# A change to a kernel

A Trainium2 kernel in Tile for eight cores. Each change is traced through the code before it is run; then its result is given, and at the end why.

## The inputs

From the reference program:

~~~python
D_MODEL = 1024
BATCH = 1
SEQ = 512
DEPTH = 2
LRU_WIDTH = D_MODEL
LRU_BLOCKS = 8
LRU_BLOCK = LRU_WIDTH // LRU_BLOCKS
CONV_WIDTH = 4
LRU_C = 8.0
FOX_HEADS = 16
FOX_HEAD_DIM = D_MODEL // FOX_HEADS
FOX_WIDTH = FOX_HEADS * FOX_HEAD_DIM
FOX_BLOCK = 128
MLSTM_HEADS = 8
MLSTM_HEAD_DIM = D_MODEL // MLSTM_HEADS
MLSTM_WIDTH = MLSTM_HEADS * MLSTM_HEAD_DIM
MLSTM_CHUNK = 64
N_BRANCHES = 3
PEER_HEADS = 8
PEER_TOPK = 16
N_KEYS = 128
N_EXPERTS = N_KEYS * N_KEYS
PEER_QDIM = 256
PEER_HALF = PEER_QDIM // 2
PEER_BLOCK = 64
NORM_EPS = 1e-6
IN_SIZES = (LRU_WIDTH, 3 * FOX_WIDTH, FOX_HEADS, 3 * MLSTM_WIDTH, 2 * MLSTM_HEADS, MLSTM_WIDTH, N_BRANCHES * D_MODEL)
IN_COLS = LRU_WIDTH + 3 * FOX_WIDTH + FOX_HEADS + 3 * MLSTM_WIDTH + 2 * MLSTM_HEADS + MLSTM_WIDTH + N_BRANCHES * D_MODEL
kernel_name = 'hybrid_rglru_fox_mlstm_peer'
~~~

The reference program's inputs, by name, type and shape, before any split over the cores:

~~~text
x: bfloat16 [1, 512, 1024]
norm1_w: bfloat16 [2, 1024]
w_in: bfloat16 [2, 1024, 11296]
lru_conv_w: bfloat16 [2, 4, 1024]
lru_conv_b: bfloat16 [2, 1024]
lru_wa: bfloat16 [2, 8, 128, 128]
lru_ba: bfloat16 [2, 1024]
lru_wx: bfloat16 [2, 8, 128, 128]
lru_bx: bfloat16 [2, 1024]
lru_lambda: bfloat16 [2, 1024]
fox_fgate_b: bfloat16 [2, 16]
mlstm_igate_b: bfloat16 [2, 8]
mlstm_fgate_b: bfloat16 [2, 8]
mlstm_norm_w: bfloat16 [2, 1024]
merge_gate_b: bfloat16 [2, 3072]
w_br_lru: bfloat16 [2, 1024, 1024]
w_br_fox: bfloat16 [2, 1024, 1024]
w_br_mlstm: bfloat16 [2, 1024, 1024]
w_out: bfloat16 [2, 1024, 1024]
norm2_w: bfloat16 [2, 1024]
peer_wq: bfloat16 [2, 1024, 2048]
peer_subkeys1: bfloat16 [2, 128, 128]
peer_subkeys2: bfloat16 [2, 128, 128]
peer_u: bfloat16 [2, 16384, 1024]
peer_v: bfloat16 [2, 16384, 1024]
final_norm_w: bfloat16 [1024]
~~~

## The kernel

This version passes the check below. Parts that the changes do not touch are left out, as marked.

~~~python
from contextlib import ExitStack
import concourse.bass as bass
from concourse import mybir
from concourse.kernels.custom_comms.mesh import tile_mesh_allgather_device, tile_mesh_alltoall_device
BF = mybir.dt.bfloat16
F16 = mybir.dt.float16
F32 = mybir.dt.float32
U32 = mybir.dt.uint32
ALU = mybir.AluOpType
AF = mybir.ActivationFunctionType
AX = mybir.AxisListType
G8 = [list(range(8))]
EPS = 1e-6
NEG = -3.0e38
C3 = ("core_a", "core_b", "hbm")
def input_shard_spec():
    return {
        "lru_conv_w": (None, None, C3),
        "lru_conv_b": (None, C3),
        "lru_wa": (None, C3, None, None),
        "lru_ba": (None, C3),
        "lru_wx": (None, C3, None, None),
# ... lines 23 to 31 left out
def kernel(tc, ins, outs):
    nc = tc.nc
    V, A, PE, GP, SP = nc.vector, nc.scalar, nc.tensor, nc.gpsimd, nc.sync
    pid = SP.partition_id()
    pidv = V.partition_id()
    NLE, EXPT, GELU = "natural_log_exp_and_others", "exp_and_others", "gelu_apprx_tanh_and_others"
    HF = [slice(0, 32), slice(32, 64)]
# ... lines 39 to 44 left out
    ):
        def mm_ps(name, dt=F32):
            return pp.tile([128, 512 if dt == F32 else 1024], dt, name=name, tag="mm")
        def sm_ps(name, dt=F32):
            return pp.tile([128, 512 if dt == F32 else 1024], dt, name=name, tag="sm")
        BUFS = {"E1": 3, "P": 2, "PT": 2, "Et": 2}
        def tl(name, shape, dt, tag):
            return ap_.tile(list(shape), dt, name=name, tag=tag, bufs=BUFS.get(tag, 1))
        def big(name, shape=(128, 8, 1024), dt=BF):
            return wp.tile(list(shape), dt, name=name, tag="big", bufs=5)
        def after(dma, inst):
            tc.add_manual_dep(dma.ins, inst.ins.name,
                              mybir.DependencyInfo(mybir.DependencyClass.Sync, mybir.DependencyReason.SCHED_ONLY),
                              reason="order")
        def preload(s):
            A.preload_act_table_set(s)
        preload(NLE)
        xin = big("xin", (128, 2, 4, 1024), BF)
        x_sb = xin[:, 0]
# ... lines 64 to 69 left out
        rows = cp.tile([128, 128], BF, name="rows")
# ... lines 71 to 73 left out
        SEG = dict(lru=0, fq=1024, fk=2048, fv=3072, mq=4112, mk=5136, mv=6160, mo=7200,
                   g0=8224, g1=9248, g2=10272)
        WO = {s: i * 128 for i, s in enumerate(("lru", "fq", "fk", "mq", "mk", "mo", "g0", "g1", "g2", "fv", "mv", "g"))}
        def load_win(l, split=False):
            wt = wp.tile([128, 8 * 1568], BF, name=f"win{l}", tag="win")
            wl = ins["w_in"][l].rearrange("(k p) c -> p k c", p=128)
            v = {s: wt[:, 8 * o:8 * o + 1024].rearrange("p (k c) -> p k c", k=8) for s, o in WO.items()}
            vv = wt[:, 8 * WO["fv"]:8 * WO["fv"] + 2048].rearrange("p (k c) -> p k c", k=8)
            v["v"] = vv
            v["fv"], v["mv"] = vv[:, :, 0:128], vv[:, :, 128:256]
            wax = wt[:, 8 * 1536:8 * 1536 + 256].rearrange("p (a c) -> p a c", a=2)
            wgl = cp.tile([128, 8, 32], BF, name=f"wgl{l}", tag="wgl")
            def ld(s):
                return SP.dma_start(out=v[s], in_=wl[:, :, bass.ds(SEG[s] + pid * 128, 128)])
            SP.dma_start(out=wgl[:, :, 0:16], in_=wl[:, :, 4096:4112])
            SP.dma_start(out=wgl[:, :, 16:32], in_=wl[:, :, 7184:7200])
            wg = v["g"]
            V.memset(wg, 0.0)
            for c, off in ((0, bass.ds(2 * pidv, 1)), (32, bass.ds(1 + 2 * pidv, 1)),
                           (64, bass.ds(24 + pidv, 1)), (96, bass.ds(16 + pidv, 1))):
                V.tensor_copy(wg[:, :, c:c + 1], wgl[:, :, off])
            ld("lru")
            ld("fq")
            SP.dma_start(out=wax[:, 0, :], in_=ins["lru_wa"][l, 0])
            SP.dma_start(out=wax[:, 1, :], in_=ins["lru_wx"][l, 0])
            v["wa"], v["wx"] = wax[:, 0, :], wax[:, 1, :]
            segs = ("fk", "fv", "mv", "mq", "mk", "mo", "g0", "g1", "g2") if l else ("fk", "mo", "fv", "mv", "g0", "mq", "mk", "g1", "g2")
            def rest(ss, m=None):
                for s in ss:
                    d = ld(s)
                    if m is not None:
                        after(d, m)
            if split:
                rest(segs[:3])
                return v, lambda m: rest(segs[3:], m)
            rest(segs)
            return v
        w_cur = load_win(0)
        for q, (r, src) in enumerate((
# ... lines 113 to 117 left out
                (54, ins["lru_lambda"][:, :]), (56, ins["mlstm_norm_w"][:, :]))):
            (A if q % 2 == 0 else GP).dma_start(out=rows[r:r + src.shape[0], :], in_=src)
        gbb = cp.tile([128, 2], BF, name="gbb")
        V.memset(gbb[:], 0.0)
# ... lines 122 to 124 left out
        identh = cp.tile([128, 128], F16, name="identh")
        identb = cp.tile([128, 128], BF, name="identb")
# ... lines 127 to 130 left out
        onesb = cp.tile([128, 128], BF, name="onesb")
        V.memset(onesb[:], 1.0)
        maskb = cp.tile([128, 128], F16, name="maskb")
# ... lines 134 to 136 left out
        mask01 = cp.tile([128, 128], F16, name="mask01")
# ... lines 138 to 140 left out
        iota = cp.tile([128, 128], F16, name="iota")
# ... lines 142 to 147 left out
        sel2 = cp.tile([128, 8, 8, 16], F16, name="sel2")
        GP.tensor_copy(sel2[0:64], sel[0:64, 0:8])
        GP.tensor_copy(sel2[64:128], sel[64:128, 8:16])
        self_ = cp.tile([128, 3, 128], F32, name="selrows")
# ... lines 152 to 156 left out
        selcol = cp.tile([128, 2], F32, name="selcol")
# ... lines 158 to 161 left out
        one11 = cp.tile([128, 1], F32, name="one11")
        V.memset(one11[:], 1.0)
        epsc = cp.tile([128, 1], F32, name="epsc")
        V.memset(epsc[:], EPS)
        tiny = cp.tile([128, 1], F32, name="tiny")
        V.memset(tiny[:], 1e-37)
        ones256 = onesb[:, 0:1].broadcast_to([128, 256])
        PTV = (0, 2, 3)
        def bass_pair(t, base):
            return [t[:, base:base + 128], t[:, base + 256:base + 384]]
        ssq = cp.tile([128, 12], F32, name="ssq")
        junk = tl("junk", [128, 2, 1024], BF, "D4")
        def stat(i):
            if i % 2 == 0:
                A.activation(junk[:, 0, :], x_sb[:, i, :], AF.Square, accum_out=ssq[:, i:i + 1])
            else:
                V.tensor_tensor_reduce(junk[:, 1, :], x_sb[:, i, :], x_sb[:, i, :], 1.0, 0.0, ALU.mult, ALU.add,
                                       ssq[:, i:i + 1])
        def scale(i):
            A.activation(ssq[:, 4 + i:5 + i], ssq[:, i:i + 1], AF.Ln, bias=epsc[:], scale=1.0 / 1024)
            A.activation(ssq[:, 8 + i:9 + i], ssq[:, 4 + i:5 + i], AF.Exp, scale=-0.5)
            V.tensor_scalar(xs[:, i, :], x_sb[:, i, :], ssq[:, 8 + i:9 + i], None, ALU.mult)
        stat(0)
        stat(1)
        scale(0)
        stat(2)
        stat(3)
        for i in range(1, 4):
            scale(i)
        cps = sm_ps("cps", BF)
        PE.transpose(cps[:, 0:128], rows[:], identb[:])
        cols = cp.tile([128, 128], F32, name="cols")
        V.tensor_copy(cols[:], cps[:, 0:128])
        n1 = lambda l: cols[:, 8 * l:8 * l + 8]
        n2 = lambda l: cols[:, 16 + 8 * l:24 + 8 * l]
        nf = cols[:, 32:40]
        cw = lambda l, k: cols[:, 40 + 4 * l + k:41 + 4 * l + k]
        cvec = lambda j, l: cols[:, 48 + 2 * j + l:49 + 2 * j + l]
        xnT = tl("xnT0", [128, 8, 512], F16, "xnT")
        tps = [(mm_ps if k % 2 == 0 else sm_ps)("tp", F16) for k in range(8)]
        for i in range(4):
            for k in range(8):
                PE.transpose(tps[k][:, i * 128:(i + 1) * 128], xs[:, i, k * 128:(k + 1) * 128], identh[:])
        for k in range(8):
            if k % 2 == 0:
                V.tensor_scalar(xnT[:, k, :], tps[k][:, 0:512], n1(0)[:, k:k + 1], None, ALU.mult)
            else:
                A.activation(xnT[:, k, :], tps[k][:, 0:512], AF.Copy, scale=n1(0)[:, k:k + 1])
        gb = cp.tile([128, 2], F32, name="gb")
        A.copy(gb[:], gbb[:])
        half = cp.tile([128, 16], F32, name="half")
        V.tensor_scalar(half[:, 0:4], cols[:, 50:54], 0.5, None, ALU.mult)
        V.tensor_scalar(half[:, 4:10], cols[:, 58:64], 0.5, None, ALU.mult)
        V.tensor_scalar(half[:, 10:12], cols[:, 56:58], 0.5, None, ALU.mult)
        hba = lambda l: half[:, l:l + 1]
        hbx = lambda l: half[:, 2 + l:3 + l]
        hgb = lambda l, b: half[:, 4 + 3 * l + b:5 + 3 * l + b]
        hnw = lambda l: half[:, 10 + l:11 + l]
        lamt = cp.tile([128, 12], F32, name="lamt")
        lam = cols[:, 54:56]
        A.activation(lamt[:, 0:2], lam, AF.Abs)
        A.activation(lamt[:, 2:4], lamt[:, 0:2], AF.Exp, scale=-1.0)
        A.activation(lamt[:, 4:6], lamt[:, 2:4], AF.Ln, bias=one11[:])
        V.tensor_scalar(lamt[:, 6:8], lam, -1.0, 0.0, ALU.mult, ALU.max)
        V.tensor_tensor(lamt[:, 8:10], lamt[:, 4:6], lamt[:, 6:8], ALU.add)
        kk = cp.tile([128, 4], F32, name="kk")
        V.tensor_scalar(kk[:, 0:2], lamt[:, 8:10], 4.0, None, ALU.mult)
        V.tensor_scalar(kk[:, 2:4], lamt[:, 8:10], -4.0, None, ALU.mult)
        tsel = cp.tile([128, 16], F32, name="tsel")
        V.tensor_reduce(tsel[:], sel[:, :, :, 0], axis=AX.X, op=ALU.add)
        tselh = cp.tile([128, 16], F16, name="tselh")
        V.tensor_copy(tselh[:], tsel[:])
        hmask = cp.tile([128, 8], F32, name="hmask")
        V.tensor_reduce(hmask[:], sel[:, :, :, 0].rearrange("p t h -> p h t"), axis=AX.X, op=ALU.add)
        xT = cp.tile([128, 8, 64], F32, name="xT")
        def own_x():
            xop = sm_ps("xop", BF)
            for k in range(8):
                PE.transpose(xop[:, k * 64:(k + 1) * 64], xo[:, k * 128:(k + 1) * 128], identb[0:64, 0:64])
            V.tensor_copy(xT[:].rearrange("p k t -> p (k t)"), xop[:, 0:512])
        class Rms:
            def __init__(self, wcol, out, sl=slice(0, 64)):
                self.wcol, self.out, self.sl, self.n = wcol, out, sl, sl.stop - sl.start
            def pre(self, ks=slice(0, 8)):
                n, sl = self.n, self.sl
                if ks.start == 0:
                    self.sq = tl("sq", [128, 8, 64], BF, "mhh")
                    self.xw = tl("xw", [128, 8, 64], F32, "mh")
                A.activation(self.sq[:, ks, 0:n], xT[:, ks, sl], AF.Square)
                V.tensor_tensor(self.xw[:, ks, 0:n], xT[:, ks, sl],
                                self.wcol[:, ks].unsqueeze(2).broadcast_to([128, ks.stop - ks.start, n]), ALU.mult)
            def mm(self):
                n = self.n
                ps = sm_ps("rms")
                for k in range(8):
                    PE.matmul(ps[:, 0:n], lhsT=onesb[:], rhs=self.sq[:, k, 0:n], start=(k == 0), stop=(k == 7))
                rs = tl("rs", [128, 2, 64], F32, "rs")
                A.activation(rs[:, 0, 0:n], ps[:, 0:n], AF.Ln, bias=epsc[:], scale=1.0 / 1024)
                A.activation(rs[:, 1, 0:n], rs[:, 0, 0:n], AF.Exp, scale=-0.5)
                V.tensor_tensor(self.out, self.xw[:, :, 0:n], rs[:, 1:2, 0:n].broadcast_to([128, 8, n]), ALU.mult)
        UT = wp.tile([128, 16, 8, 128], BF, name="UT")
        def load_u(l, i):
            return SP.dma_start(out=UT[:, i].rearrange("p k e -> p (k e)"),
                                in_=ins["peer_u"][l][i * 128:(i + 1) * 128, :])
        class Ustream:
            def __init__(self, end):
                self.i, self.end = 0, end
            def go(self, n):
                for _ in range(n):
                    i = self.i
                    if i >= self.end:
                        return
                    utp = mm_ps("utp", BF)
                    for k in range(8):
                        PE.transpose(utp[:, k * 128:(k + 1) * 128], UT[:, i, k, :], identb[:])
                    (V.tensor_copy if i % 2 == 0 else A.copy)(UT[:, i].rearrange("p k e -> p (k e)"), utp[:])
                    self.i += 1
        class Mixer:
            def __init__(self, l, w, xnT):
                self.l, self.w, self.xnT = l, w, xnT
                self.first = None
                self.scr = big(f"scr{l}", (128, 4096), F32)
                self.grow = self.scr[:, 0:2048].rearrange("p (j t) -> p j t", j=4)
                self.gz = self.grow[:, 1, :]
                self.lr = self.grow
                self.negc = self.scr[:, 2048:3072].rearrange("p (j t) -> p j t", j=2)
                self.Mb = self.scr[:, 3072:3584]
                self.og = self.scr[:, 3584:4096]
                self.zp = tl("zp", [128, 515], F32, "zp")
                V.memset(self.zp[:, 0:3], 0.0)
                self.lrx = tl("lrx", [128, 512], F32, "lrx")
                self.fqT = tl("fqT", [128, 512], F16, "fqT")
                self.fkT = tl("fkT", [128, 512], F16, "fkT")
                self.mqT = tl("mqT", [128, 512], F16, "mqT")
                self.mkT = tl("mkT", [128, 512], F16, "mkT")
                self.vx = tl("vx", [128, 4, 257], F16, "vx")
                V.memset(self.vx[:, :, 256:257], 1.0)
                self.xc = tl("xc", [128, 512], F32, "xc")
                self.xch = tl("xch", [128, 512], F16, "E1")
                self.yb = tl("yb", [128, 4, 128], F16, "E1")
                self.snd = tl("snd", [128, 8, 6, 64], F16, "A8")
                self.fst = tl("fst", [128, 4, 3, 2], F32, "fst")
                self.ss = tl("ss", [128, 2, 512], F32, "D4")
                self.col = tl("col", [128, 4, 5], F32, "col")
                self.Em = tl("Em", [128, 1280], F16, "C4")
                self.mst = tl("mst", [128, 4, 12], F32, "mst")
                self.mh = None
                self.mr = tl("mr", [128, 8], F32, "mr")
                self.mhh = None
                self.P, self.PT, self.sp, self.rp = {}, {}, {}, {}
            def proj(self, seg, h):
                ps = mm_ps("proj")
                for k in range(8):
                    m = PE.matmul(ps[:, 0:256], lhsT=self.w[seg][:, k, :], rhs=self.xnT[:, k, 256 * h:256 * h + 256],
                                  start=(k == 0), stop=(k == 7))
                    if h == 1 and self.first is None:
                        self.first = m
                return ps[:, 0:256]
            def hs(self, h):
                return slice(256 * h, 256 * h + 256)
            def p_lru(self, h):
                A.copy(self.zp[:, 3 + 256 * h:259 + 256 * h], self.proj("lru", h))
            def p_g(self, h):
                A.activation(self.gz[:, self.hs(h)], self.proj("g", h), AF.Identity, bias=gb[:, self.l:self.l + 1])
            def p_fq(self, h):
                A.activation(self.fqT[:, self.hs(h)], self.proj("fq", h), AF.Copy, scale=0.125)
            def p_fk(self, h):
                V.tensor_copy(self.fkT[:, self.hs(h)], self.proj("fk", h))
            def p_mq(self, h):
                A.activation(self.mqT[:, self.hs(h)], self.proj("mq", h), AF.Copy, scale=128.0 ** -0.5)
            def p_mk(self, h):
                V.tensor_copy(self.mkT[:, self.hs(h)], self.proj("mk", h))
            def p_v(self, i):
                vps = mm_ps("vps")
                for k in range(8):
                    PE.matmul(vps[:, 0:256], lhsT=self.xnT[:, k, i * 128:(i + 1) * 128], rhs=self.w["v"][:, k, :],
                              start=(k == 0), stop=(k == 7))
                V.tensor_copy(self.vx[:, i, 0:256], vps[:, 0:256])
            def slot(self, s, h):
                return self.snd[:, :, s, HF[h]]
            def tok(self, apx):
                return apx.rearrange("p (r j) -> p r j", r=8)
            def p_gate(self, b, h):
                A.activation(self.slot(3 + b, h), self.tok(self.proj(f"g{b}", h)), AF.Identity, bias=hgb(self.l, b), scale=0.5)
            def p_og(self, h):
                og = self.og[:, self.hs(h)]
                A.activation(og, self.proj("mo", h), AF.Tanh, scale=0.5)
                V.tensor_scalar(og, og, 1.0, hnw(self.l), ALU.add, ALU.mult)
            def g_chain(self, h):
                g, hs = self.grow, self.hs(h)
                gz = self.gz[:, hs]
                t = self.og[:, hs]
                A.activation(t, gz, AF.Abs)
                A.activation(t, t, AF.Exp, scale=-1.0)
                A.activation(t, t, AF.Ln, bias=one11[:])
                V.scalar_tensor_tensor(t, gz, 0.0, t, ALU.min, ALU.subtract)
                V.tensor_tensor_scan(g[:, 3, hs], ones256, t, 0.0 if h == 0 else g[:, 3, 255:256], ALU.mult, ALU.add)
            def g_fix(self, h):
                hs = self.hs(h)
                V.tensor_copy(self.grow[96:97, 3, hs], self.gz[96:97, hs])
            def conv(self, h):
                l, zp, hs = self.l, self.zp, self.hs(h)
                xc = self.xc[:, hs]
                o = 256 * h
                V.tensor_scalar(xc, zp[:, 3 + o:259 + o], cw(l, 3), cvec(0, l), ALU.mult, ALU.add)
                for k in range(3):
                    V.scalar_tensor_tensor(xc, zp[:, k + o:k + o + 256], cw(l, k), xc, ALU.mult, ALU.add)
            def lru_gates(self, h):
                hs = self.hs(h)
                A.copy(self.xch[:, hs], self.xc[:, hs])
                rp = self.rp[h] = mm_ps("rp")
                PE.matmul(rp[:, 0:256], lhsT=self.w["wa"], rhs=self.xch[:, hs], start=True, stop=True)
                PE.matmul(rp[:, 256:512], lhsT=self.w["wx"], rhs=self.xch[:, hs], start=True, stop=True)
            def lru_act(self, h):
                l, hs, lr, rp = self.l, self.hs(h), self.lr, self.rp[h]
                t3, l0, l1, l2 = self.lrx[:, hs], lr[:, 0, hs], lr[:, 1, hs], lr[:, 2, hs]
                A.activation(l0, rp[:, 0:256], AF.Tanh, bias=hba(l), scale=0.5)
                A.activation(l1, rp[:, 256:512], AF.Tanh, bias=hbx(l), scale=0.5)
                A.activation(l2, l0, AF.Exp, bias=kk[:, 2 + l:3 + l], scale=kk[:, 2 + l:3 + l])
                A.activation(l0, l0, AF.Tanh, bias=kk[:, l:l + 1], scale=kk[:, l:l + 1])
                V.tensor_tensor(t3, l2, l2, ALU.mult)
                V.scalar_tensor_tensor(t3, t3, 1.0, l0, ALU.add, ALU.mult)
                V.scalar_tensor_tensor(l1, l1, 1.0, self.xc[:, hs], ALU.add, ALU.mult)
            def lru_end(self, h):
                hs, lr, t3 = self.hs(h), self.lr, self.lrx[:, self.hs(h)]
                A.activation(t3, t3, AF.Ln, bias=tiny[:])
                A.activation(t3, t3, AF.Exp, scale=0.5)
                V.scalar_tensor_tensor(lr[:, 1, hs], lr[:, 1, hs], 0.5, t3, ALU.mult, ALU.mult)
                V.tensor_tensor_scan(lr[:, 0, hs], lr[:, 2, hs], lr[:, 1, hs], 0.0 if h == 0 else lr[:, 0, 255:256],
                                     ALU.mult, ALU.add)
            def lru_out(self, h):
                A.copy(self.slot(0, h), self.tok(self.lr[:, 0, self.hs(h)]))
            def m_eps(self, h):
                hs = self.hs(h)
                eps_ = sm_ps("eps_")
                PE.matmul(eps_[:, 0:256], lhsT=self_[:, 2, :], rhs=self.grow[:, 3, hs], start=True, stop=True)
                V.tensor_tensor_scan(self.Mb[:, hs], ones256, eps_[:, 0:256], 0.0 if h == 0 else self.Mb[:, 255:256],
                                     ALU.mult, ALU.max)
            def m_col(self, h):
                colp = sm_ps("colp")
                for jj in range(2):
                    j = 2 * h + jj
                    PE.matmul(colp[:, 4 * jj:4 * jj + 2], lhsT=self.grow[:, 3, j * 128:(j + 1) * 128], rhs=selcol[:],
                              start=True, stop=True)
                    PE.matmul(colp[:, 4 * jj + 2:4 * jj + 3], lhsT=self.Mb[0:1, j * 128:(j + 1) * 128], rhs=one11[0:1, :],
                              start=True, stop=True)
                c = self.col[:, 2 * h:2 * h + 2, :]
                V.tensor_copy(c[:, :, 0:3], colp[:, 0:8].rearrange("p (j x) -> p j x", j=2)[:, :, 0:3])
                V.tensor_tensor(c[:, :, 3], c[:, :, 1], c[:, :, 2], ALU.add)
                A.activation(c[:, :, 4], c[:, :, 3], AF.Exp, scale=-1.0)
            EB = {0: [(0, [(0, 0, 0), (1, 1, 256)], 384)],
                  1: [(384, [(0, 2, 0), (1, 2, 256)], 512), (896, [(2, 2, 0), (3, 3, 256)], 384)]}
            def epos(self, j, i):
                for base, blks, _ in self.EB[i // 2]:
                    for jj, q0, o in blks:
                        if jj == j:
                            return base + o + (i - q0) * 128
            def m_sp(self, h):
                for gi, (base, blks, n) in enumerate(self.EB[h]):
                    sp = self.sp[gi] = sm_ps("sp")
                    for j, q0, o in blks:
                        w = (2 * h + 2 - q0) * 128
                        PE.matmul(sp[:, o:o + w], lhsT=self.mkT[:, j * 128:(j + 1) * 128],
                                  rhs=self.mqT[:, q0 * 128:q0 * 128 + w], start=True, stop=True)
            def m_E(self, h):
                for gi, (base, blks, n) in enumerate(self.EB[h]):
# ... lines 428 to 432 left out
                    E = self.Em[:, base:base + n]
# ... lines 434 to 458 left out
            def m_ln(self, h):
                mst, mh, mr = self.mst, self.mh, self.mr
                A.activation(mr[:, 2 * h:2 * h + 2], mst[:, 2 * h:2 * h + 2, 9], AF.Ln, bias=epsc[:])
                A.activation(mr[:, 4 + 2 * h:6 + 2 * h], mr[:, 2 * h:2 * h + 2], AF.Exp, scale=-0.5)
                if self.mhh is None:
                    self.mhh = tl("mhh", [128, 4, 128], F16, "mhh")
                for i in (2 * h, 2 * h + 1):
                    V.tensor_scalar(self.mhh[:, i, :], mh[:, i, :], mst[:, i, 8:9], mr[:, 4 + i:5 + i],
                                    ALU.subtract, ALU.mult)
            def m_out(self, h):
                mtp = sm_ps("mtp", F16)
                for i in range(2):
                    PE.transpose(mtp[:, i * 128:(i + 1) * 128], self.mhh[:, 2 * h + i, :], identh[:])
                V.tensor_tensor(self.slot(2, h), self.tok(mtp[:, 0:256]), self.tok(self.og[:, self.hs(h)]), ALU.mult)
            def f_negc(self, h):
                hs = self.hs(h)
                ncp = sm_ps("ncp")
                for x in range(2):
                    PE.matmul(ncp[:, 256 * x:256 * x + 256], lhsT=self_[:, x, :], rhs=self.grow[:, 3, hs], start=True, stop=True)
                A.copy(self.negc[:, :, hs], ncp[:].rearrange("p (x t) -> p x t", x=2))
            def f_S(self, qt):
                n = (qt + 1) * 128
                fst = self.fst[:, qt]
                for x in range(2):
                    S = mm_ps("S")
                    hp = slice(64 * x, 64 * x + 64)
                    PE.matmul(S[:, 0:n], lhsT=self.fqT[hp, qt * 128:n], rhs=self.fkT[hp, 0:n], start=True, stop=False)
                    PE.matmul(S[:, n - 128:n], lhsT=identh[:], rhs=maskb[:], start=False, stop=True)
                    V.tensor_tensor_reduce(self.ss[:, x, 0:n], S[:, 0:n], self.negc[:, x, 0:n], 1.0, NEG, ALU.add, ALU.max,
                                           fst[:, 0, x:x + 1])
                V.tensor_scalar(fst[:, 1, :], fst[:, 0, :], -1.0, None, ALU.mult)
            def f_E(self, qt):
                n = (qt + 1) * 128
                fst = self.fst[:, qt]
                P = self.P[qt] = tl("P", [128, 2, 512], F16, "P")
                for x in range(2):
                    A.activation(P[:, x, 0:n], self.ss[:, x, 0:n], AF.Exp, bias=fst[:, 1, x:x + 1],
                                 accum_out=fst[:, 2, x:x + 1])
                V.reciprocal(fst[:, 0, :], fst[:, 2, :])
            def f_T(self, qt):
                n = (qt + 1) * 128
                ptp = sm_ps("ptp", F16)
                for x in range(2):
                    for j in range(qt + 1):
                        PE.transpose(ptp[:, x * n + j * 128:x * n + (j + 1) * 128], self.P[qt][:, x, j * 128:(j + 1) * 128],
                                     identh[:])
                PT = self.PT[qt] = tl("PT", [128, 1024], F16, "PT")
                (V.tensor_copy if qt in PTV else A.copy)(PT[:, 0:2 * n], ptp[:, 0:2 * n])
            def f_O(self, qt):
                n = (qt + 1) * 128
                op = sm_ps("op")
                for x in range(2):
                    for j in range(qt + 1):
                        PE.matmul(op[:, 64 * x:64 * x + 64], lhsT=self.PT[qt][:, x * n + j * 128:x * n + (j + 1) * 128],
                                  rhs=self.vx[:, j, 64 * x:64 * x + 64], start=(j == 0), stop=(j == qt))
                V.tensor_tensor(self.yb[:, qt, :].rearrange("p (x d) -> p x d", x=2),
                                op[:, 0:128].rearrange("p (x d) -> p x d", x=2),
                                self.fst[:, qt, 0, :].unsqueeze(2).broadcast_to([128, 2, 64]), ALU.mult)
            def f_Y(self, qt):
                ytp = sm_ps("ytp", F16)
                PE.transpose(ytp[:, 0:128], self.yb[:, qt, :], identh[:])
                r0 = 4 * (qt % 2)
                V.tensor_copy(self.snd[:, r0:r0 + 4, 1, HF[qt // 2]], ytp[:, 0:128].rearrange("p (r j) -> p r j", r=4))
            def whole(self, us):
                seq(self, us, """g0 lru0 g1 lru1 gch0 conv0 fq0 gch1 conv1 fk0 fix0 fix1 mq0 mk0 lrug0 eps0 negc0 lrug1
                    EXPT lact0 og0 v0 v1 S0 col0 lact1 og1 sp0 NLE E0 eps1 negc1 S1 mE0 fq1 T0 E1 lend0 fk1 nps0 O0 T1
                    mq1 lend1 Y0 mk1 col1 O1 ln0 v2 S2 sp1 Y1 v3 E2 mout0 lout0 S3 mE1 gate00 gate01 T2 E3 lout1
                    gate10 nps1 O2 gate11 T3 gate20 Y2 ln1 O3 gate21 u Y3 mout1""")
            def part1(self, us, hook1, hook2):
                seq(self, us, "g0 lru0 fq0")
                hook1()
                seq(self, us, "gch0 conv0 fk0 v0")
                hook2()
                seq(self, us, """fix0 v1 lrug0 eps0 negc0 mq0 EXPT lact0 og0 mk0 S0 col0 sp0 E0 gate00 S1 mE0 gate10 T0
                    E1 gate20 nps0""")
            def part2(self, us):
                seq(self, us, """g1 lru1 NLE gch1 O0 T1 fq1 conv1 fk1 fix1 lend0 Y0 O1 mq1 mk1 eps1 negc1 ln0 lrug1 Y1
                    v2 EXPT lact1 og1 NLE v3 mout0 lout0 S2 col1 sp1 u E2 S3 mE1 gate01 T2 E3 lend1 gate11 nps1 O2 T3
                    gate21 Y2 ln1 lout1 u O3 Y3 mout1""")
        def seq(m, us, text):
            names = dict(g=m.p_g, lru=m.p_lru, fq=m.p_fq, fk=m.p_fk, mq=m.p_mq, mk=m.p_mk, v=m.p_v, og=m.p_og,
                         gch=m.g_chain, fix=m.g_fix, conv=m.conv, lrug=m.lru_gates, lact=m.lru_act, lend=m.lru_end,
                         lout=m.lru_out, eps=m.m_eps, col=m.m_col, sp=m.m_sp, mE=m.m_E, nps=m.m_nps, ln=m.m_ln,
                         mout=m.m_out, negc=m.f_negc, S=m.f_S, E=m.f_E, T=m.f_T, O=m.f_O, Y=m.f_Y)
            for t in text.split():
                if t in ("EXPT", "NLE"):
                    preload(EXPT if t == "EXPT" else NLE)
                elif t == "u":
                    us.go(1)
                elif t.startswith("gate"):
                    m.p_gate(int(t[4]), int(t[5]))
                else:
                    names[t[:-1]](int(t[-1]))
        class Vphase:
            def __init__(self, l, act, wrc, vt):
                self.l, self.act, self.wrc, self.vt = l, act, wrc, vt
            def coef(self, hh):
                for i4 in range(4):
                    s4 = slice(4 * i4, 4 * i4 + 4)
                    wv_ = self.wrc[hh][:, :, s4, :].rearrange("p r i t -> p i r t")
                    V.tensor_tensor(wv_, self.act[:].rearrange("p i (r t) -> p i r t", r=8)[:, s4, :, HF[hh]],
                                    wv_, ALU.mult)
                self.ysn = tl("ysn", [128, 8, 8, 32], F16, "D4")
            def k(self, hh, k):
                vp = mm_ps("vp")
                for i in range(16):
                    m = PE.matmul(vp[:, 0:256], lhsT=self.vt[i // 8][:, i % 8, k * 128:(k + 1) * 128],
                              rhs=self.wrc[hh][:, :, i, :], start=(i == 0), stop=(i == 15))
                (V.tensor_copy if k % 2 == 0 else A.copy)(
                    self.ysn[:, :, k, :], vp[:, 0:256].rearrange("p (r t) -> p r t", r=8))
                return m
            def send(self):
                self.yrc = tl("yrc", [128, 8, 8, 32], F16, "C4")
                tile_mesh_alltoall_device(tc, self.yrc[:].rearrange("p r k t -> p r (k t)"),
                                          self.ysn[:].rearrange("p r k t -> p r (k t)"), replica_groups=G8)
            def red(self, hh):
                yp = sm_ps("yp")
                for r in range(8):
                    PE.matmul(yp[:, 0:256], lhsT=identh[:], rhs=self.yrc[:, r].rearrange("p k t -> p (k t)"),
                              start=(r == 0), stop=(r == 7))
                V.tensor_tensor(xT[:, :, HF[hh]], xT[:, :, HF[hh]],
                                yp[:, 0:256].rearrange("p (k t) -> p k t", k=8), ALU.add)
        def final_half(hh, rms, fT):
            ob = tl("ob", [32, 1024], BF, "Et")
            fp = sm_ps("fp", BF)
            for k in range(8):
                PE.transpose(fp[0:32, k * 128:(k + 1) * 128], fT[:, k, :], identb[:])
            V.tensor_copy(ob[:, 0:512], fp[0:32, 0:512])
            A.copy(ob[:, 512:1024], fp[0:32, 512:1024])
            og_ = big(f"og{hh}", (32, 8, 1024))
            tile_mesh_allgather_device(tc, og_[:], ob[:], "R p f -> S p R f", replica_groups=G8)
            SP.dma_start(out=outs[0][0, 256 * hh:256 * hh + 256, :].rearrange("(r t) d -> t r d", r=8), in_=og_[:])
        own_x()
        def load_merge(l, dep):
            wbr = []
            for nme in ("w_br_lru", "w_br_fox", "w_br_mlstm", "w_out"):
                t = big(f"{nme}_{l}")
                for q in range(4):
                    d = SP.dma_start(out=t[:, 2 * q:2 * q + 2, :],
                                     in_=ins[nme][l].rearrange("(k p) c -> p k c", p=128)[:, 2 * q:2 * q + 2, :])
                    if dep is not None:
                        after(d, dep)
                wbr.append(t)
            return wbr[:3], wbr[3]
        def load_sub(l):
            t = tl("subn", [128, 2, 128], BF, "subn")
            SP.dma_start(out=t[:, 0, :], in_=ins["peer_subkeys1"][l])
            SP.dma_start(out=t[:, 1, :], in_=ins["peer_subkeys2"][l])
            return t
        mix = Mixer(0, w_cur, xnT)
        us_next = Ustream(12)
        for l in range(2):
            w = w_cur
            us = us_next
            if l == 0:
                wbr, wo = load_merge(0, None)
                subn = load_sub(0)
                for i in range(12):
                    load_u(0, i)
                mix.whole(us)
            else:
                subn = load_sub(1)
                mix.part2(us)
                wbr, wo = load_merge(1, mix.first)
            rcvb = big(f"rcv{l}", (128, 4096), F32)
            rcv = rcvb[:, 0:1536].bitcast(F16).rearrange("p (r s t) -> p r s t", r=8, s=6)
            tile_mesh_alltoall_device(tc, rcv.rearrange("p r s t -> p r (s t)"),
                                      mix.snd[:].rearrange("p r s t -> p r (s t)"), replica_groups=G8)
            subT = tl("subT", [128, 2, 128], BF, "subT")
            sbp = sm_ps("sbp", BF)
            for j in range(2):
                PE.transpose(sbp[:, j * 128:(j + 1) * 128], subn[:, j, :], identb[:])
            V.tensor_copy(subT[:].rearrange("p j n -> p (j n)"), sbp[:, 0:256])
            wq = [wp.tile([128, 8, 1024], BF, name=f"wq0_{l}", tag="win"), big(f"wq1_{l}")]
            us.go(8)
            preload(EXPT)
            A.activation(rcv[:, :, 3:6, :], rcv[:, :, 3:6, :], AF.Tanh)
            preload(NLE)
            mT = tl("mT", [128, 8, 64], F16, "mT")
            macc = rcvb[:, 1536:3072].rearrange("p (b j t) -> p b j t", b=3, j=8)
            for b in range(3):
                mp = mm_ps("mp")
                for j in range(8):
                    for k in range(8):
                        m = PE.matmul(mp[:, j * 64:(j + 1) * 64], lhsT=wbr[b][:, k, j * 128:(j + 1) * 128],
                                      rhs=rcv[:, k, b, :], start=(k == 0), stop=(k == 7))
                        if b == 0 and j == 0 and k == 0:
                            for hf in range(2):
                                for q in range(4):
                                    after(SP.dma_start(out=wq[hf][:, 2 * q:2 * q + 2, :],
                                                       in_=ins["peer_wq"][l].rearrange("(k p) c -> p k c", p=128)[
                                                           :, 2 * q:2 * q + 2, hf * 1024:(hf + 1) * 1024]), m)
                        if k == 7 and j % 4 == 3 and b == 2:
                            js = slice(j - 3, j + 1)
                            V.scalar_tensor_tensor(macc[:, b, js], rcv[:, js, 3 + b, :], 1.0,
                                                   mp[:, (j - 3) * 64:(j + 1) * 64].rearrange("p (j t) -> p j t", j=4),
                                                   ALU.add, ALU.mult)
                            V.tensor_tensor(mT[:, js], macc[:, 0, js], macc[:, 2, js], ALU.add)
                if b < 2:
                    V.scalar_tensor_tensor(macc[:, b], rcv[:, :, 3 + b, :], 1.0, mp[:].rearrange("p (j t) -> p j t", j=8),
                                           ALU.add, ALU.mult)
                if b == 1:
                    V.tensor_tensor(macc[:, 0], macc[:, 0], macc[:, 1], ALU.add)
            us.go(2)
            hown = tl("hown", [128, 8, 64], F16, "hown")
            r2 = Rms(n2(l), hown[:])
            xps = [mm_ps("xp"), mm_ps("xp")]
            for jh in range(2):
                xp = xps[jh]
                ks = slice(4 * jh, 4 * jh + 4)
                for j in range(4):
                    for k in range(8):
                        PE.matmul(xp[:, j * 64:(j + 1) * 64], lhsT=wo[:, k, (4 * jh + j) * 128:(4 * jh + j + 1) * 128],
                                  rhs=mT[:, k, :], start=(k == 0), stop=(k == 7))
                xk = xT[:, ks].rearrange("p k t -> p (k t)")
                V.scalar_tensor_tensor(xk, xp[:, 0:256], 0.5, xk, ALU.mult, ALU.add)
                r2.pre(ks)
            us.go(1)
            r2.mm()
            us.go(16)
            hnT = tl(f"hnT{l}", [128, 8, 512], F16, "xnT")
            tile_mesh_allgather_device(tc, hnT[:].rearrange("p k (r t) -> p k r t", r=8), hown[:],
                                       "R p k t -> S p k R t", replica_groups=G8)
            qT = tl("qT", [128, 2, 4, 16, 8], F16, "zp")
            qps = [sm_ps("qp"), sm_ps("qp")]
            for hw in range(2):
                for hf in range(2):
                    for h in range(4 * hw, 4 * hw + 4):
                        c = (h % 4) * 256 + hf * 128
                        for k in range(8):
                            PE.matmul(qps[hf][:, h * 64:(h + 1) * 64], lhsT=wq[hw][:, k, c:c + 128],
                                      rhs=hown[:, k, :], start=(k == 0), stop=(k == 7))
            sps = [sm_ps("s1p"), sm_ps("s2p")]
            for hf in range(2):
                (V.tensor_copy if hf == 0 else A.copy)(
                    qT[:, hf], qps[hf][:].rearrange("p (h t T) -> p T t h", h=8, T=4))
            for hf in range(2):
# ... lines 696 to 702 left out
            wsnb = big(f"wsn{l}", (128, 2, 8, 16, 8, 4), F16)
            v1 = tl("v1", [128, 4, 16], F32, "v1")
            v2 = tl("v2", [128, 4, 16], F32, "v2")
            i1 = tl("i1", [128, 4, 16], U32, "i1")
            for T in range(4):
# ... lines 708 to 710 left out
                tr2 = tl("tr2", [128, 128], F32, "fqT")
                V.max(v1[:, T, 0:8], s1)
                V.match_replace(tr1[:], v1[:, T, 0:8], s1, NEG)
                V.max(v1[:, T, 8:16], tr1[:])
                V.max_index(i1[:, T, 0:8], v1[:, T, 0:8], s1)
                V.max_index(i1[:, T, 8:16], v1[:, T, 8:16], tr1[:])
                V.max(v2[:, T, 0:8], s2)
                V.match_replace(tr2[:], v2[:, T, 0:8], s2, NEG)
                V.max(v2[:, T, 8:16], tr2[:])
            cand = tl("cand", [128, 4, 100], F32, "vx")
            V.tensor_tensor(cand[:, :, 0:64].rearrange("p T (a b) -> p T a b", a=4),
                            v1[:, :, 0:4].unsqueeze(3).broadcast_to([128, 4, 4, 16]),
                            v2[:].unsqueeze(2).broadcast_to([128, 4, 4, 16]), ALU.add)
            V.tensor_tensor(cand[:, :, 64:100].rearrange("p T (a b) -> p T a b", a=12),
                            v1[:, :, 4:16].unsqueeze(3).broadcast_to([128, 4, 12, 3]),
                            v2[:, :, 0:3].unsqueeze(2).broadcast_to([128, 4, 12, 3]), ALU.add)
            ct = tl("ct", [128, 4, 16], F32, "ct")
            for T in range(4):
# ... lines 729 to 735 left out
            V.tensor_tensor(sm[:, 0], ct[:], b16(ct[:, :, 0:1]), ALU.subtract)
            V.tensor_tensor(sm[:, 2], v1[:], b16(v1[:, :, 0:1]), ALU.subtract)
            V.scalar_tensor_tensor(z[:, 2, :], v1[:, :, 0], -1.0, v1[:, :, 0], ALU.mult, ALU.max)
            V.scalar_tensor_tensor(z[:, 3, :], v2[:, :, 0], -1.0, v2[:, :, 0], ALU.mult, ALU.max)
            V.tensor_tensor(z[:, 2, :], z[:, 2, :], z[:, 3, :], ALU.add)
            V.tensor_tensor(z[:, 2, :], z[:, 2, :], sm[:, 0, :, 15], ALU.subtract)
            V.tensor_tensor(z[:, 4, :], ct[:, :, 15], v2[:, :, 0], ALU.subtract)
            V.scalar_tensor_tensor(z[:, 5, :], z[:, 2, :], -(2.0 ** -19), z[:, 4, :], ALU.mult, ALU.add)
            V.tensor_tensor(sm[:, 5], b16(z[:, 5, :].unsqueeze(2)), v1[:], ALU.subtract)
            V.tensor_scalar(sm[:, 5], sm[:, 5], 1.0, None, ALU.min)
            sc = tl("sc", [128, 4, 128], F32, "Et")
            V.tensor_tensor(sc[:], sps[1][:].rearrange("p (T n) -> p T n", T=4),
                            v2[:, :, 0:1].broadcast_to([128, 4, 128]), ALU.subtract)
            def load_v(j, m):
                for q in range(4):
                    after(SP.dma_start(out=vt[j][:, 2 * q:2 * q + 2, :],
                                       in_=vsrc[:, 8 * j + 2 * q:8 * j + 2 * q + 2, :]), m)
            up_ = [None]
            def u_tile(i, part=0):
                if us.i <= i + 1:
                    us.end = 16
                    us.go(i + 2 - us.i)
                up = up_[0] = mm_ps("up") if part < 2 else up_[0]
                for k in ((0, 1, 2, 3, 4, 5, 6, 7), (0, 1, 2, 3), (4, 5, 6, 7))[part]:
                    m = PE.matmul(up[:], lhsT=UT[:, i, k, :], rhs=hnT[:, k, :], start=(k == 0), stop=(k == 7))
                if part == 1:
                    return
                if i == 0:
                    if l == 0:
                        for ii in range(12, 16):
                            after(load_u(0, ii), m)
                    load_v(0, m)
                A.activation(act[:, i, :], up[:], AF.Gelu_apprx_tanh)
            preload(GELU)
            ui = 0
            while ui < 6:
                u_tile(ui)
                ui += 1
            preload(NLE)
            ehl = tl("ehl", [128, 2, 512], F16, "xc")
            elo = tl("elo", [128, 512], F16, "mkT")
# ... lines 777 to 780 left out
            A.activation(sm[:, 3], sm[:, 2], AF.Exp)
            for hh, hp in enumerate((slice(0, 64), slice(64, 128))):
                A.activation(ehl[hp, hh, :], scf[hp, :], AF.Copy, scale=4096.0)
                V.scalar_tensor_tensor(elo[hp, :], scf[hp, :], 4096.0, ehl[hp, hh, :], ALU.mult, ALU.subtract)
                SP.dma_start(out=ehl[slice(64, 128) if hh == 0 else slice(0, 64), hh, :], in_=elo[hp, :])
            preload(GELU)
            V.tensor_reduce(z[:, 0, :], sm[:, 1], axis=AX.X, op=ALU.add)
# ... lines 788 to 810 left out
            def er_mm(t):
                er = sm_ps("er")
                er_last[0] = PE.matmul(er[:], lhsT=sel2[:, t % 8].rearrange("p h k -> p (h k)"), rhs=ehl[:, t // 8, :],
                          start=True, stop=True)
                ec = tl("ec", [128, 512], F16, "E1")
                A.activation(ec[:], er[:], AF.Copy, scale=1.0 / 4096)
                return er, ec
            def p_mm(t, er, ec):
                if t % 2 == 0:
                    pair[0] = tl("Pm", [128, 2, 4, 128], F16, "P"), tl("Am", [128, 2, 4, 128], F16, "PT")
                Pm, Am = pair[0][0][:, t % 2], pair[0][1][:, t % 2]
                for T in range(4):
                    V.scalar_tensor_tensor(Pm[:, T, :], er[:, T * 128:(T + 1) * 128], rw[:, 0, T, t:t + 1],
                                           ec[:, T * 128:(T + 1) * 128], ALU.is_ge, ALU.mult)
                    (V if T < 2 else GP).tensor_scalar(Am[:, T, :], iota[:], rw[:, 2, T, t:t + 1], rw[:, 1, T, t:t + 1],
                                                       ALU.is_equal, ALU.mult)
                return Pm, Am
            wrc = [wrb[:, 0], wrb[:, 1]]
            wsn = [wsnb[:, 0], wsnb[:, 1]]
            def w_mm(t, pa):
                hh, tt = t // 8, t % 8
                wps = mm_ps("wps")
                for T in range(4):
                    PE.matmul(wps[:, T * 128:(T + 1) * 128], lhsT=pa[0][:, T, :], rhs=pa[1][:, T, :], start=True, stop=True)
                A.copy(wsn[hh][:, :, :, tt, :].rearrange("p c i T -> p (c i) T"),
                       wps[:].rearrange("p (T ci) -> p ci T", T=4))
                if tt == 7:
                    tile_mesh_alltoall_device(tc, wrc[hh].rearrange("p r i t -> p r (i t)"),
                                              wsn[hh].rearrange("p c i t T -> p c (i t T)"), replica_groups=G8)
            vph = Vphase(l, act, wrc, vt)
            vk = 0
            while ui < 10:
                u_tile(ui)
                ui += 1
            ers = [er_mm(0), er_mm(1)]
            pa = p_mm(0, *ers[0])
            load_v(1, er_last[0])
            if l == 0:
                w_cur, win_rest = load_win(1, True)
            for t in range(16):
                if t < 14:
                    ers.append(er_mm(t + 2))
                nxt = p_mm(t + 1, *ers[t + 1]) if t < 15 else None
                if l == 0 and t == 9:
                    win_rest(er_last[0])
                if t < 12:
                    u_tile(10 + t // 2, 1 + t % 2)
                if t == 11:
                    vph.coef(0)
                if t >= 12:
                    vph.k(0, vk)
                    vk += 1
                w_mm(t, pa)
                pa = nxt
            if l == 0:
                for i in range(8):
                    after(load_u(1, i), er_last[0])
            while vk < 8:
                m = vph.k(0, vk)
                vk += 1
                if l == 0 and vk == 5:
                    for i in range(8, 16):
                        after(load_u(1, i), m)
            vph.send()
            yA = vph.yrc
            vph.coef(1)
            for k in range(3):
                vph.k(1, k)
            vph2 = Vphase(l, act, wrc, vt)
            vph2.yrc = yA
            preload(NLE)
            vph2.red(0)
            if l == 0:
                xown = tl("xown", [128, 8, 64], F16, "hown")
                rr = [Rms(n1(1), xown[:, :, HF[h]], HF[h]) for h in range(2)]
            else:
                fTs = [tl(f"fT{h}", [128, 8, 32], BF, f"fT{h}") for h in range(2)]
                rr = [Rms(nf, fTs[h][:], HF[h]) for h in range(2)]
            rr[0].pre()
            vph.k(1, 3)
            rr[0].mm()
            if l == 0:
                xnT = tl("xnT1", [128, 8, 512], F16, "xnT")
                def ag(h):
                    tile_mesh_allgather_device(
                        tc, xnT[:, :, 256 * h:256 * h + 256].rearrange("p k (r t) -> p k r t", r=8), xown[:, :, HF[h]],
                        "R p k t -> S p k R t", replica_groups=G8)
                ag(0)
            else:
                vph.k(1, 4)
                final_half(0, rr[0], fTs[0])
            for k in range(4 if l == 0 else 5, 8):
                vph.k(1, k)
            vph.send()
            if l == 0:
                us_next = Ustream(16)
                mix = Mixer(1, w_cur, xnT)
                def redb():
                    vph.red(1)
                    rr[1].pre()
                def rmsb():
                    rr[1].mm()
                    ag(1)
                mix.part1(us_next, redb, rmsb)
            else:
                vph.red(1)
                rr[1].pre()
                rr[1].mm()
                final_half(1, rr[1], fTs[1])
~~~

## The check

Each version is built for the chip and then run in the instruction-level simulator with its race detector on. The run must end, and the outputs must be finite and agree with the reference within bounds. A version can fail by a data race, a semaphore race, a deadlock, NaN or inf, wrong values, a read of memory that it has not written, or a refusal by the build. The simulator fills memory that was never written with NaN and refuses most reads of bytes that still belong to an earlier tile. Tile gives a tile its slot at its first write; tiles of one tag take their slots in the order in which the code first writes them, while other ready work may be reordered; a deadlock over slots is found when the kernel is built. The race detector takes semaphore waits and drains, with what follows from them, as order. Queue order serves between TensorE's matmuls and transposes, except in the row-tile case below; on another engine it does not order a compute instruction's write after an earlier compute instruction's read, whatever the distance. It also counts as data races, when nothing orders them, two engines on one PSUM bank and 32-partition quadrant, reads included; two matmuls from different row tiles of one tiling mode into one bank and quadrant; and two Pool instructions in which different Q7 cores both read or both write the same 16 partitions, the cores being counted from each operand's start partition. A wait on an engine's compute instruction covers its earlier compute instructions. Most reads of SBUF or PSUM bytes last written under another tensor's name are refused, padding included.

## Change 1, to the kernel above

~~~diff
--- before.py
+++ after.py
@@ -191,7 +191,7 @@
         cps = sm_ps("cps", BF)
         PE.transpose(cps[:, 0:128], rows[:], identb[:])
         cols = cp.tile([128, 128], F32, name="cols")
-        V.tensor_copy(cols[:], cps[:, 0:128])
+        A.copy(cols[:], cps[:, 0:128])
         n1 = lambda l: cols[:, 8 * l:8 * l + 8]
         n2 = lambda l: cols[:, 16 + 8 * l:24 + 8 * l]
         nf = cols[:, 32:40]
@@ -203,7 +203,7 @@
             for k in range(8):
                 PE.transpose(tps[k][:, i * 128:(i + 1) * 128], xs[:, i, k * 128:(k + 1) * 128], identh[:])
         for k in range(8):
-            if k % 2 == 0:
+            if k % 2 == 0 or k == 7:
                 V.tensor_scalar(xnT[:, k, :], tps[k][:, 0:512], n1(0)[:, k:k + 1], None, ALU.mult)
             else:
                 A.activation(xnT[:, k, :], tps[k][:, 0:512], AF.Copy, scale=n1(0)[:, k:k + 1])
@@ -520,21 +520,23 @@
                 r0 = 4 * (qt % 2)
                 V.tensor_copy(self.snd[:, r0:r0 + 4, 1, HF[qt // 2]], ytp[:, 0:128].rearrange("p (r j) -> p r j", r=4))
             def whole(self, us):
-                seq(self, us, """g0 lru0 g1 lru1 gch0 conv0 fq0 gch1 conv1 fk0 fix0 fix1 mq0 mk0 lrug0 eps0 negc0 lrug1
-                    EXPT lact0 og0 v0 v1 S0 col0 lact1 og1 sp0 NLE E0 eps1 negc1 S1 mE0 fq1 T0 E1 lend0 fk1 nps0 O0 T1
-                    mq1 lend1 Y0 mk1 col1 O1 ln0 v2 S2 sp1 Y1 v3 E2 mout0 lout0 S3 mE1 gate00 gate01 T2 E3 lout1
-                    gate10 nps1 O2 gate11 T3 gate20 Y2 ln1 O3 gate21 u Y3 mout1""")
+                seq(self, us, "g0 lru0 g1 lru1")
+                own_x()
+                seq(self, us, """gch0 conv0 fq0 gch1 conv1 fk0 fix0 fix1 mq0 mk0 lrug0 v0 eps0 negc0 v1 lrug1
+                    EXPT lact0 og0 S0 col0 lact1 og1 sp0 NLE E0 eps1 negc1 S1 mE0 fq1 T0 E1 lend0 fk1 mq1 nps0 O0 T1
+                    lend1 mk1 Y0 col1 O1 ln0 v2 S2 sp1 Y1 v3 E2 mout0 lout0 S3 mE1 gate00 gate01 T2 E3 lout1
+                    gate10 gate11 T3 nps1 O2 gate20 O3 Y2 ln1 gate21 u Y3 mout1""")
             def part1(self, us, hook1, hook2):
                 seq(self, us, "g0 lru0 fq0")
                 hook1()
                 seq(self, us, "gch0 conv0 fk0 v0")
                 hook2()
-                seq(self, us, """fix0 v1 lrug0 eps0 negc0 mq0 EXPT lact0 og0 mk0 S0 col0 sp0 E0 gate00 S1 mE0 gate10 T0
+                seq(self, us, """fix0 v1 lrug0 mq0 eps0 negc0 EXPT lact0 og0 mk0 S0 col0 sp0 E0 gate00 S1 mE0 gate10 T0
                     E1 gate20 nps0""")
             def part2(self, us):
-                seq(self, us, """g1 lru1 NLE gch1 O0 T1 fq1 conv1 fk1 fix1 lend0 Y0 O1 mq1 mk1 eps1 negc1 ln0 lrug1 Y1
-                    v2 EXPT lact1 og1 NLE v3 mout0 lout0 S2 col1 sp1 u E2 S3 mE1 gate01 T2 E3 lend1 gate11 nps1 O2 T3
-                    gate21 Y2 ln1 lout1 u O3 Y3 mout1""")
+                seq(self, us, """g1 lru1 NLE gch1 O0 T1 fq1 conv1 fk1 fix1 lend0 Y0 mq1 O1 mk1 eps1 negc1 ln0 v2 lrug1 Y1
+                    EXPT lact1 og1 NLE v3 mout0 lout0 S2 col1 sp1 u E2 S3 mE1 gate01 T2 E3 gate11 T3 lend1 nps1 O2
+                    gate21 O3 Y2 ln1 lout1 u Y3 mout1""")
         def seq(m, us, text):
             names = dict(g=m.p_g, lru=m.p_lru, fq=m.p_fq, fk=m.p_fk, mq=m.p_mq, mk=m.p_mk, v=m.p_v, og=m.p_og,
                          gch=m.g_chain, fix=m.g_fix, conv=m.conv, lrug=m.lru_gates, lact=m.lru_act, lend=m.lru_end,
@@ -552,12 +554,14 @@
         class Vphase:
             def __init__(self, l, act, wrc, vt):
                 self.l, self.act, self.wrc, self.vt = l, act, wrc, vt
-            def coef(self, hh):
-                for i4 in range(4):
+            def coef(self, hh, groups=(0, 1, 2, 3)):
+                for i4 in groups:
                     s4 = slice(4 * i4, 4 * i4 + 4)
                     wv_ = self.wrc[hh][:, :, s4, :].rearrange("p r i t -> p i r t")
                     V.tensor_tensor(wv_, self.act[:].rearrange("p i (r t) -> p i r t", r=8)[:, s4, :, HF[hh]],
                                     wv_, ALU.mult)
+                if 3 not in groups:
+                    return
                 self.ysn = tl("ysn", [128, 8, 8, 32], F16, "D4")
             def k(self, hh, k):
                 vp = mm_ps("vp")
@@ -588,7 +592,6 @@
             og_ = big(f"og{hh}", (32, 8, 1024))
             tile_mesh_allgather_device(tc, og_[:], ob[:], "R p f -> S p R f", replica_groups=G8)
             SP.dma_start(out=outs[0][0, 256 * hh:256 * hh + 256, :].rearrange("(r t) d -> t r d", r=8), in_=og_[:])
-        own_x()
         def load_merge(l, dep):
             wbr = []
             for nme in ("w_br_lru", "w_br_fox", "w_br_mlstm", "w_out"):
@@ -630,16 +633,18 @@
                 PE.transpose(sbp[:, j * 128:(j + 1) * 128], subn[:, j, :], identb[:])
             V.tensor_copy(subT[:].rearrange("p j n -> p (j n)"), sbp[:, 0:256])
             wq = [wp.tile([128, 8, 1024], BF, name=f"wq0_{l}", tag="win"), big(f"wq1_{l}")]
-            us.go(8)
+            us.go(8 if l == 0 else 8)
             preload(EXPT)
             A.activation(rcv[:, :, 3:6, :], rcv[:, :, 3:6, :], AF.Tanh)
             preload(NLE)
             mT = tl("mT", [128, 8, 64], F16, "mT")
             macc = rcvb[:, 1536:3072].rearrange("p (b j t) -> p b j t", b=3, j=8)
             for b in range(3):
-                mp = mm_ps("mp")
+                mps = [mm_ps("mp")]
+                mps.append(mm_ps("mp") if b == 2 else mps[0])
                 for j in range(8):
                     for k in range(8):
+                        mp = mps[j // 4]
                         m = PE.matmul(mp[:, j * 64:(j + 1) * 64], lhsT=wbr[b][:, k, j * 128:(j + 1) * 128],
                                       rhs=rcv[:, k, b, :], start=(k == 0), stop=(k == 7))
                         if b == 0 and j == 0 and k == 0:
@@ -659,7 +664,7 @@
                                            ALU.add, ALU.mult)
                 if b == 1:
                     V.tensor_tensor(macc[:, 0], macc[:, 0], macc[:, 1], ALU.add)
-            us.go(2)
+            us.go(1 if l == 0 else 2)
             hown = tl("hown", [128, 8, 64], F16, "hown")
             r2 = Rms(n2(l), hown[:])
             xps = [mm_ps("xp"), mm_ps("xp")]
@@ -848,6 +853,8 @@
             if l == 0:
                 w_cur, win_rest = load_win(1, True)
             for t in range(16):
+                if t == 10:
+                    vph.coef(0, (0, 1, 2))
                 if t < 14:
                     ers.append(er_mm(t + 2))
                 nxt = p_mm(t + 1, *ers[t + 1]) if t < 15 else None
@@ -856,7 +863,7 @@
                 if t < 12:
                     u_tile(10 + t // 2, 1 + t % 2)
                 if t == 11:
-                    vph.coef(0)
+                    vph.coef(0, (3,))
                 if t >= 12:
                     vph.k(0, vk)
                     vk += 1
~~~

### Trace

1. Hunks in order.
 - `cols` is now filled by `A.copy` from `cps` (tag sm).
 - `xnT[:, 7]` moves from ScalarE to VectorE.
 - `whole` runs `own_x()` after `g0 lru0 g1 lru1` and is reordered (v0, v1, mq1, mk1, Y0, T3, nps1, O2, O3, Y2); `part1` moves mq0; `part2` moves mq1, v2, T3, lend1, O2, O3, Y2. Tags mm, sm, P, PT are touched.
 - `coef` takes `groups`; `ysn` (tag D4) is made only when 3 is in `groups`.
 - The early `own_x()` goes.
 - `us.go(8 if l == 0 else 8)` changes nothing.
 - For b = 2, `mp` becomes two mm tiles.
 - `us.go(2)` becomes 1 for l = 0.
 - `coef(0)` is split between t = 10 and t = 11.

2. `A.copy(cols[:], cps[:, 0:128])`: a bf16 PSUM source, an fp32 SBUF destination, 128 columns. The Trainium skill's PSUM page lets ScalarE read any dtype at element alignment. The readers of `cols` (`n1`, `n2`, `nf`, `cw`, `cvec`, `half`, `lam`) come later under the same tile name, and Tile makes the cross-engine waits. Legal.

3. `k % 2 == 0 or k == 7`: VectorE handles k = 0, 2, 4, 6, 7 and ScalarE 1, 3, 5. Every k is written once. `tps[7]` is its own PSUM tile, hence its own bank, so the engine change puts no second engine on it. The scalar column is fp32 and the output F16, as for k = 6.

4. `own_x` inside `whole`: can the name fail? It is a function of `kernel`, and the method reads it at call time, after its definition. `whole` runs only for l = 0, so `xT` is written once. The first reader or updater of `xT` is the `scalar_tensor_tensor` on `xk` after `wo`, followed by `r2.pre`; both come after `mix.whole(us)`. No reader precedes it.

5. Does the later `own_x` hold a slot too long? `xop` is one sm tile, written by eight transposes (512 BF columns, 1 KiB) and read by one V copy. The earlier sm tiles `cps` and `tps` are drained by instructions before it. The tile `xo` itself is allocated in lines left out, so its tag cannot be told. `x_sb` is one half of `xin`, and `xs` too is defined out of view. The new first writes before `own_x` are the memsets of `zp` and `vx`, the `load_merge` tiles, the UT loads, `scr0` and the four mm tiles of `proj`. Nothing printed shows `xo` sharing a tag with those; this stays a small doubt.

6. `whole`, first part: `lrug0 v0 eps0 negc0 v1 lrug1`. mm tiles: rp0, vps, vps, rp1. The two vps are evacuated by `V.tensor_copy(self.vx[:, i, 0:256], ...)` and depend on nothing later. rp0 lives until lact0 and rp1 until lact1, so at least two of the mm slots keep moving if there are four. The count is left out, but `tps` keeps four mm tiles open across its i loop, so at least four exist. og0 and S0 (two tiles) then sit beside rp1: the two S tiles are freed by `tensor_tensor_reduce`, which needs negc0, already earlier. No cycle.

7. Data order in `whole`. gz is `grow[:, 1]`, which is also `lr[:, 1]`, overwritten by lact. fix0 and fix1 precede lact0, so gz is read first. eps0 and negc0 follow fix0. mq1 before nps0 writes `mqT[:, 256:512]`; sp0 read columns 0:256. sp1 needs mq1 and mk1, and both precede it. Y0 follows O0; O1 follows T1. Table loads: lact and og Tanh stay under EXPT; lend and ln stay under NLE. The moved items use V copies, Copy or Identity, fillers in every set.

8. `whole`, tail: `S3 mE1 gate00 gate01 T2 E3 lout1 gate10 gate11 T3 nps1 O2 gate20 O3 Y2`. T3 now precedes O2, so PT[2] and PT[3] are both live. `BUFS` gives PT two slots: PT[3] takes the slot of PT[1], last read by O1, well earlier. P[3] takes the slot of P[1], read by T1. So does T3 deadlock? On the printed tiles, no. `ptp` for qt 3 is 1024 F16 columns, exactly 2 KiB. sm tiles ptp2, ptp3, nps, op are each drained by a following copy. m_E and m_nps are partly left out, so their own tags are not judged.
 O3 writes `yb[:, 3]` and reads `vx` blocks 0 to 3, v3 being earlier. Y2 reads `yb[:, 2]` after O2.

9. `part1`: mq0 before eps0 is independent of it; both precede sp0. `part2`: v2 moves before `lrug1`, using one mm tile. O1 after mq1 still follows T1. In `T2 E3 gate11 T3 lend1 nps1 O2 gate21 O3 Y2 ln1 lout1 u Y3 mout1`, T3 follows E3, O2 follows T2, O3 follows T3, Y3 follows O3, lout1 follows lend1, and lend1 follows lact1 with NLE between. PT again has two live tiles. The first-write order of xch, then yb, in tag E1 is unchanged.

10. `mps`: b = 0 and 1 have `mps[1] = mps[0]`, so after the loop `mp` is the full tile and `mp[:]` covers eight blocks. For b = 2, j = 0..3 write columns 0:256 of tile 0, read at j = 3; j = 4..7 write columns 256:512 of tile 1, read at j = 7 as `mp[:, 256:512]`. Does any read reach the unwritten half? At j = 3 the read is 0:256 of tile 0; at j = 7 it is 256:512 of tile 1. No. The accumulation group of each j starts and stops within itself. Two tiles are live, then xp0 and xp1; no reader waits on a later tile.

11. Ustream(12), l = 0: `u` gives 1, go(8) gives 9, go(1) gives 10, go(1) gives 11, go(16) stops at 12. Previously 12 was reached before `r2.mm`. `u_tile(0)` needs `us.i > 1`: it is 12. For i = 11, `us.i <= 12` sets `end = 16`, with UT 12 to 15 loaded at i = 0. No tile is transposed twice.

12. `coef` split. `u_tile(10 + t // 2, 1 + t % 2)`: t = 0 and 1 complete tile 10, t = 2 and 3 tile 11, t = 8 and 9 tile 14, t = 10 and 11 tile 15. At the start of t = 10, `act[:, 0:15]` is written; groups 0, 1, 2 need 0 to 11. Group 3 runs at t = 11 after `act[:, 15]`. `wrc[0]` comes from the all-to-all issued in w_mm(7). Each group is multiplied once: three at t = 10, one at t = 11. `ysn` is made at t = 11, before `k(0, 0)` at t = 12. `coef(1)` uses all four.

13. Could the earlier coef block VectorE for ever? It waits on the all-to-all fed by `wsn[0]`, written by `A.copy` in w_mm(0) to w_mm(7). Those need p_mm(0) to p_mm(7), all earlier in the code (on VectorE and, for part of `Am`, on `GP`). p_mm(10) was also issued at t = 9. Every core follows the same order, so no cycle. The write to `wrc[0]` is seen by the matmuls in `k` through the tile's dependences.

14. No fault follows from the printed lines. The riskiest new access is the t = 10 read of `act`, closed by `u_tile(10 + t // 2, 1 + t % 2)`, which finishes tile 11 at t = 3; next is T3 ahead of O2, closed by `"PT": 2`. The residue is the unseen tag of `xo` and the unseen m_nps, where a slot deadlock would be the likeliest failure. A pass is forecast.

Verdict before the run: it passes the check (chance of passing: 86 in 100).

### Result

The version passed the check.

## Why change 1 passed

A near version read memory that it had not written, or went out of bounds:

~~~text
concourse.bass_interp.WorkerFailure: Worker process crashed during simulation: 1 (exit code 1), 2 (exit code 1), 3 (exit code 1), 4 (exit code 1), 5 (exit code 1), 6 (exit code 1), 7 (exit code 1), 8 (exit code 1)
Worker 1 raised RuntimeError: Attempt to read data for sbuf tensor act0_1476 (id: 85) accessed memory that's potentially conflicting with
- w_br_mlstm_0_332 (line 54, id: 58)
(The other workers' errors are in this exception's `raised`, and on stderr.)
~~~

From that version to this one:

~~~diff
--- before.py
+++ after.py
@@ -555,10 +555,12 @@
             def __init__(self, l, act, wrc, vt):
                 self.l, self.act, self.wrc, self.vt = l, act, wrc, vt
-            def coef(self, hh):
-                for i4 in range(4):
+            def coef(self, hh, groups=(0, 1, 2, 3)):
+                for i4 in groups:
                     s4 = slice(4 * i4, 4 * i4 + 4)
                     wv_ = self.wrc[hh][:, :, s4, :].rearrange("p r i t -> p i r t")
                     V.tensor_tensor(wv_, self.act[:].rearrange("p i (r t) -> p i r t", r=8)[:, s4, :, HF[hh]],
                                     wv_, ALU.mult)
+                if 3 not in groups:
+                    return
                 self.ysn = tl("ysn", [128, 8, 8, 32], F16, "D4")
             def k(self, hh, k):
@@ -853,5 +855,5 @@
             for t in range(16):
                 if t == 10:
-                    vph.coef(0)
+                    vph.coef(0, (0, 1, 2))
                 if t < 14:
                     ers.append(er_mm(t + 2))
@@ -861,4 +863,6 @@
                 if t < 12:
                     u_tile(10 + t // 2, 1 + t % 2)
+                if t == 11:
+                    vph.coef(0, (3,))
                 if t >= 12:
                     vph.k(0, vk)
~~~

The easiest place to break was the early `coef` at t = 10. There `u_tile(10 + t // 2, 1 + t % 2)` has finished tiles 10 to 14 only (t = 9 completes 14). Tile 15 gets its first half of matmuls at t = 10, and its `A.activation(act[:, i, :], up[:], AF.Gelu_apprx_tanh)` is issued at t = 11.

Group 3 of `coef` reads `act` tiles 12 to 15, so it must come after that. The line `vph.coef(0, (3,))` under `if t == 11`, placed after `u_tile`, keeps it there; `vph.coef(0, (0, 1, 2))` at t = 10 reads tiles 0 to 11, the last of them written at t = 3.

The near version called `vph.coef(0)` at t = 10 with all four groups. Its message names a read of `act0` that meets bytes of `w_br_mlstm_0`: the part of the slot that `act` had not yet rewritten still belonged to the merge weights. Likely that is tile 15, the only one of the sixteen not yet written in program order. Tile derives its waits from accesses already traced, so a read traced before its writer gets no wait for it. The refusal comes from the message and the check's rules; the write order comes from the code.

On a chip. No chip run of this version is shown, and a pass in the simulator leaves that open.

The trace in hindsight. The forecast was right. Step 12 decided it: `act[:, 0:15]` written at t = 10, groups 0 to 2 need tiles 0 to 11, and group 3 follows tile 15 at t = 11. Recounted, this holds.

Step 10 also holds: `mp[:, 256:512]` of the second tile is read only at j = 7. Step 11's count 1, 9, 10, 11, 12 holds.

Step 9's listed orders on `part2` hold: T3 after E3, O2 after T2, O3 after T3, Y3 after O3.

Three details are false, though none changes the forecast. Step 7 says that the moved items use V copies, Copy or Identity, and step 8 that `op` is drained by a copy; O2 and O3 end in a `V.tensor_tensor` with `ALU.mult`, which needs no activation table and still frees `op`, and the body of nps1 is not printed. Step 5's list of new first writes before `own_x` leaves out `subn`, which `load_sub(0)` now writes first.

Steps 5, 8 and 14 left the tag of `xo` and the hidden parts of m_E and m_nps open; the pass settles for this build that no deadlock or stale read arises there.

To carry over. When a consumer that reads a whole tile is moved earlier in a loop that is still filling that tile, list which slices are written at the new place, and leave the part that reads the last slices after their write.
